# A change to a kernel

A Trainium2 kernel in raw Bass. Each change is traced through the code before it is run; then its result is given, and at the end why.

## The inputs

From the reference program:

~~~python
D_MODEL = 1024
BATCH = 1
SEQ = 128
DEPTH = 2
DEC_BATCH = 1
DEC_SEQ = 256
PAST_LEN = 128
GRID_W = 64
EPS = 1e-6
ROPE_BASE = 10000.0
N_EVEN = (DEPTH + 1) // 2
N_ODD = DEPTH // 2
DA_HEADS = 4
DA_DIM = 64
DA_WIDTH = DA_HEADS * 2 * DA_DIM
Q_BLOCK = 128
GLA_HEADS = 4
GLA_DK = 64
GLA_DV = 128
GLA_WIDTH = GLA_HEADS * GLA_DV
GLA_GATE_RANK = 16
GLA_TAU = 16.0
GLA_CHUNK = 64
MIX_WIDTH = DA_WIDTH + GLA_WIDTH
IN0_WIDTHS = (2 * DA_HEADS * DA_DIM, 2 * DA_HEADS * DA_DIM, DA_HEADS * 2 * DA_DIM,
              GLA_HEADS * GLA_DK, GLA_HEADS * GLA_DK, GLA_HEADS * GLA_DV, GLA_HEADS * GLA_DV,
              2 * GLA_GATE_RANK)
IN0_WIDTH = sum(IN0_WIDTHS)
S5_GROUP_CH = 16
S5_GROUPS = D_MODEL // S5_GROUP_CH
S5_P = 64
PEER_HEADS = 8
PEER_NKEYS = 128
PEER_N = PEER_NKEYS * PEER_NKEYS
PEER_QDIM = 256
PEER_TOPK = 16
PEER_TOKEN_BLOCK = 128
kernel_name = "hybrid_diffusion_prefix_step"
F32 = jnp.float32
~~~

The reference program's inputs, by name, type and shape:

~~~text
x_prompt: float32 [1, 128, 1024]
x_sample: float32 [1, 256, 1024]
cache_da_k: float32 [1, 1, 128, 8, 64]
cache_da_v: float32 [1, 1, 128, 4, 128]
state_gla: float32 [1, 1, 2, 4, 64, 128]
state_s5: float32 [1, 1, 2, 64, 64, 2]
c: float32 [1, 1024]
c_ctx: float32 [1024]
ada_w: float32 [2, 1024, 6144]
ada_b: float32 [2, 6144]
norm_g: float32 [2, 2, 1024]
final_norm_g: float32 [1024]
mix0_w_in: float32 [1, 1024, 3104]
mix0_w_out: float32 [1, 1024, 1024]
da_lam: float32 [1, 4, 64]
da_subln_g: float32 [1, 128]
gla_gate_up: float32 [1, 2, 16, 256]
gla_gate_bias: float32 [1, 2, 256]
gla_norm_g: float32 [1, 128]
s5_w_in: float32 [1, 1024, 1024]
s5_a_re: float32 [1, 2, 64, 64]
s5_a_im: float32 [1, 2, 64, 64]
s5_log_dt: float32 [1, 2, 64]
s5_b_re: float32 [1, 2, 64, 64, 16]
s5_b_im: float32 [1, 2, 64, 64, 16]
s5_c_re: float32 [1, 2, 64, 16, 64]
s5_c_im: float32 [1, 2, 64, 16, 64]
s5_d: float32 [1, 1024]
s5_w_out: float32 [1, 1024, 2048]
peer_w_query: float32 [2, 1024, 2048]
peer_sub_keys: float32 [2, 8, 2, 128, 128]
peer_u: float32 [2, 16384, 1024]
peer_v: float32 [2, 16384, 1024]
~~~

## The kernel

This version passes the check below. Parts that the changes do not touch are left out, as marked.

~~~python
import math
from contextlib import ExitStack
import numpy as np
import concourse.bass as bass
from concourse import mybir
from concourse.alu_op_type import AluOpType as ALU
ACT = mybir.ActivationFunctionType
F32 = mybir.dt.float32
F32R = mybir.dt.float32r
F16 = mybir.dt.float16
I32 = mybir.dt.int32
U32 = mybir.dt.uint32
X_AXIS = mybir.AxisListType.X
P = 128
D = 1024
KC = D // P
T = 384
# ... lines 18 to 27 left out
NEG = -3.0e38
# ... lines 29 to 35 stand in the diff
NCAND = sum(CAND_LEN)
C_ID, C_ST, C_LEN, C_I16, C_IOTA = 0, 128, 144, 160, 176
C_KEEP = 304
C_ROT, C_MF, C_MB, C_CH, C_COS, C_SIN = 304, 432, 560, 688, 1072, 1328
C_ALL = 1584
def constants():
# ... lines 42 to 61 left out
    row = (pos // 64).astype(np.float32)[:, None] * inv
# ... lines 63 to 69 left out
        self.nc, self.sems, self.name, self.mem = nc, sems, name, ExitStack()
# ... lines 71 to 74 left out
    def sb(self, name, shape, dt=F32):
        return self.mem.enter_context(self.nc.sbuf_tensor(f"{self.name}_{name}", shape, dt))
    def ps(self, name, shape):
        return self.mem.enter_context(self.nc.psum_tensor(f"{self.name}_{name}", shape, F32))
    def sem(self, name):
        return self.sems.new(f"{self.name}_{name}")
# ... lines 81 to 91 left out
    def __init__(self, eng, sem, base=0):
        self.eng, self.sem, self.base, self.n = eng, sem, base, 0
# ... lines 94 to 99 left out
def r32(ap):
    return ap.bitcast(F32R)
def hi_part(nc, out, x):
    return nc.vector.tensor_copy(r32(out), x)
def lo_part(nc, out, x, hi):
    return nc.vector.tensor_tensor(r32(out), x, hi, ALU.subtract)
def modulation(nc, sems, cx, d, sp5, y, first):
    NW = 3
    N = EARLY_MODS // 4
    with Stage(nc, sems, "mod") as s:
        w = s.sb("w", [P, NW, KC, 512])
        bias, cond, sg, row = s.sb("bias", [P, EARLY_MODS]), s.sb("cond", [P, KC, 2]), s.sb("sg", [P, KC, 2]), s.sb("row", [P, NW, 512])
# ... lines 112 to 117 left out
        xloaded, squared, added, meant, rooted = (s.sem(x) for x in ("x_loaded", "squared", "squares_added", "meant", "rooted"))
# ... lines 119 to 200 left out
                def add(a, b):
                    return nc.vector.tensor_tensor(y[:, KC + a], y[:, KC + a], y[:, KC + b], ALU.add)
# ... lines 203 to 231 left out
    N, SPLIT = 3, 2
# ... lines 233 to 235 left out
        self.loaded, self.high, self.split = [s.sem(f"w{i}_loaded") for i in range(self.N)], s.sem("high"), s.sem("split")
    def load(self, sp, i):
        sp.dma_start(self.raw[i], self.tiles[i]).then_inc(self.loaded[i], 16)
# ... lines 239 to 416 left out
def norm(nc, sems, cx, name, hi, lo, layer=0, which=0, m=None, gate=None, final=None):
    with Stage(nc, sems, name) as s:
        sq, root, rstd, h = s.sb("sq", [P, KC, T]), s.sb("root", [P, T]), s.sb("rstd", [P, T]), s.sb("h", [P, KC, T])
        ss = s.ps("ss", [P, T])
        ready, squared, summed, rooted, own, stored = (s.sem(x) for x in ("x_ready", "squared", "summed", "rooted", "dve", "stored"))
        with nc.Block() as block:
            @block.tensor
            def _(pe):
                for k in range(KC):
                    pe.wait_ge(squared, k + 1)
                    mm = pe.matmul(ss[:], cx.ones[:], sq[:, k], start=k == 0, stop=k == KC - 1)
                mm.then_inc(summed, 1)
            @block.scalar
            def _(act):
                for k in range(KC):
                    act.wait_ge(ready, k + 1)
                    nc.scalar.activation(sq[:, k], cx.x[:, k], ACT.Square).then_inc(squared, 1)
                act.wait_ge(summed, 1)
                nc.scalar.activation(root[:], ss[:], ACT.Sqrt, bias=cx.eps[:, 0:1], scale=1.0 / D).then_inc(rooted, 1)
# ... lines 436 to 468 left out
                def _(sp):
                    sp.wait_ge(stored, KC)
                    sp.dma_start(final, h[:]).then_inc(ready, 16)
                    sp.wait_ge(ready, KC + 16)
class Norm:
    def __init__(self, nc, s, cx, hi, lo, layer, which, sq, h, root, rstd):
        self.nc, self.cx, self.hi, self.lo, self.layer, self.which = nc, cx, hi, lo, layer, which
        self.sq, self.h, self.root, self.rstd = sq, h, root, rstd
        self.squared, self.summed, self.rooted, self.inverted = (s.sem(f"n_{x}") for x in ("squared", "summed", "rooted", "inverted"))
        self.scaled, self.shifted, self.high, self.ready = (s.sem(f"n_{x}") for x in ("scaled", "shifted", "high", "ready"))
# ... lines 479 to 487 left out
        nc, cx = self.nc, self.cx
# ... lines 489 to 504 left out
        nc, cx = self.nc, self.cx
# ... lines 506 to 515 left out
        nc, cx = self.nc, self.cx
# ... lines 517 to 525 left out
class Rows:
    AHEAD = 2
    def __init__(self, nc, s, cx, d, first, n, at, silu, ring, used):
        self.nc, self.cx, self.d, self.first, self.n, self.at = nc, cx, d, first, n, at
        self.silu, self.ring, self.spare = silu, ring, used
        self.filled, self.used = s.sem("silu_loaded"), s.sem("row_used")
        self.loaded = [s.sem(f"row{b}_loaded") for b in range(self.AHEAD)]
    def begin(self, sp, kept=True):
        sp.dma_start(self.silu, self.d["silu" if kept else "cond_rows"]).then_inc(self.filled, 16)
    def load(self, sp, i):
        if i >= self.AHEAD:
            sp.wait_ge(self.used, i - self.AHEAD + 1)
        sp.dma_start(self.ring[:, i % self.AHEAD], self.d["ada_rows"][self.first + i]).then_inc(self.loaded[i % self.AHEAD], 16)
    def products(self, dve, i):
        b = i % self.AHEAD
        dve.wait_ge(self.loaded[b], i // self.AHEAD * 16 + 16)
        if i:
            dve.wait_ge(self.used, i)
        else:
            dve.wait_ge(self.filled, 16)
        for c, out in ((0, self.spare), (1, self.ring[:, b])):
            ins = self.nc.vector.scalar_tensor_tensor(out, self.ring[:, b], 1.0, self.silu[:, c], ALU.mult, ALU.mult,
                                                      accum_out=self.cx.modT[:, self.at + i, c:c + 1])
        ins.then_inc(self.used, 1)
# ... lines 550 to 556 stand in the diff
        acc, tr = s.ps("acc", [P, NW, 512]), s.ps("tr", [P, 2, 512])
        with Stage(nc, sems, "nrm") as x:
            h = x.sb("h", [P, KC, T])
            x.sb("free", [P, KC, T])
        with Stage(nc, sems, "row") as x:
            silu, ring, spare, vt = x.sb("silu", [P, 2, D]), x.sb("ring", [P, Rows.AHEAD, D]), x.sb("spare", [P, D]), x.sb("vt", [P, 2, T])
            x.sb("rest", [P, 2 * KC * T - 5 * D - 2 * T])
        loaded = [s.sem(f"w{i}_loaded") for i in range(NW)]
        high, split, summed, copied = (s.sem(x) for x in ("high", "split", "summed", "copied"))
        turned, placed, tables = s.sem("v_turned"), s.sem("v_placed"), s.sem("tables_loaded")
        sig, rsilu, rstored = s.sem("sigmoid"), s.sem("silu_rows"), s.sem("silu_rows_stored")
        nm = Norm(nc, s, cx, hi, lo, 0, 0, y, h, None, None)
        rows = Rows(nc, s, cx, d, 0, IN_ROWS, EARLY_MODS, silu[:], ring[:], spare[:])
        def raw(i):
            return first.raw[i] if i < First.N else w[:, i % NW]
        with nc.Block() as block:
            @block.sync
            def _(sp):
                for i in range(First.N, N):
# ... lines 576 to 578 left out
                    if i == NW + 2:
                        sp.wait_ge(nm.ready, KC)
                        rows.begin(sp, kept=False)
                    if i == NW + 6:
                        sp.wait_ge(rsilu, 1)
                        sp.dma_start(d["silu"], silu[:]).then_inc(rstored, 16)
                        rows.load(sp, 0)
                        rows.load(sp, 1)
                    if i == 12:
# ... lines 588 to 595 stand in the diff
            @block.tensor
            def _(pe):
                def product(i):
# ... lines 599 to 606 left out
                    for k in range(KC):
                        if i == 0:
                            pe.wait_ge(nm.ready, k + 1)
# ... lines 610 to 662 left out
            def _(dve):
                def low(i):
# ... lines 665 to 670 left out
                for i in range(First.SPLIT, N):
# ... lines 672 to 682 left out
                        chain.inner(dve, 0)
# ... lines 684 to 691 stand in the diff
    def __init__(self, nc, sems, layer):
        self.nc, self.layer = nc, layer
        with Stage(nc, sems, f"pq{layer}") as s:
            self.ur, self.uh, self.ul = (s.sb(x, [P, 2, KC, P]) for x in ("ur", "uh", "ul"))
            self.sum, self.last = s.sb("sum", [P, T]), s.sb("last", [P, T])
            self.loaded = [s.sem(f"q{b}_loaded") for b in range(2)]
            self.high, self.low, self.squared, self.added = (s.sem(f"q_{x}") for x in ("high", "low", "squared", "added"))
    def load(self, sp, d, b):
        src = d["w_query"][self.layer, b:b + 1]
        sp.dma_start(self.ur[:, b], src.rearrange("a p k m -> p (a k) m")).then_inc(self.loaded[b], 16)
# ... lines 702 to 721 stand in the diff
        s.sb("first", [P, 2 * First.SPLIT * KC * P])
# ... lines 723 to 725 left out
        acc, sq = s.ps("acc", [P, NW, 512]), s.sb("sq", [P, Ahead.RING, T])
        silu, ring, spare = s.sb("silu", [P, 2, D]), s.sb("ring", [P, Rows.AHEAD, D]), s.sb("spare", [P, D])
        bias, normg, one = s.sb("bias", [P, IN_ROWS + OUT_ROWS]), s.sb("normg", [P, KC]), s.sb("one", [P, KC, 2])
        loaded = [s.sem(f"w{i}_loaded") for i in range(NW)]
        high, split, summed, updated = (s.sem(x) for x in ("high", "split", "summed", "x_updated"))
        small, own = s.sem("small_loaded"), s.sem("dve")
        rows = Rows(nc, s, cx, d, IN_ROWS, OUT_ROWS, EARLY_MODS + IN_ROWS, silu[:], ring[:], spare[:])
        def raw(i):
            return first.raw[i] if i < First.N else w[:, i % NW]
        with nc.Block() as block:
            @block.sync
            def _(sp):
                def load(i):
                    if i >= NW + First.N:
                        sp.wait_ge(split, i - NW - First.SPLIT + 1)
                    sp.dma_start(w[:, i % NW], d["w_out0"][i]).then_inc(loaded[i % NW], 16)
# ... lines 742 to 757 left out
            def _(dve):
                st = Steps(dve, own)
                def low(i):
# ... lines 761 to 776 left out
                biased(0, IN_ROWS)
                for i in range(N):
                    if i + First.SPLIT < N:
# ... lines 780 to 791 stand in the diff
                for i in range(N):
# ... lines 793 to 806 left out
            def _(act):
                def high_part(i):
# ... lines 809 to 815 left out
                    nc.scalar.activation(r32(wh[u]), raw(i), ACT.Copy).then_inc(high, 1)
# ... lines 817 to 821 left out
                for i in range(N):
                    if i + NW < N:
                        high_part(i + NW)
                    if 2 <= i < 4:
# ... lines 826 to 837 stand in the diff
        w, wh, wl = (s.sb(x, [P, NW, KC, P]) for x in ("w", "wh", "wl"))
        g, sg, m, sq = s.sb("g", [P, KC, T]), s.sb("sg", [P, 2, T]), s.sb("m", [P, 2, T]), s.sb("sq", [P, Ahead.RING, T])
        acc = s.ps("acc", [P, NW, 512])
        loaded = [s.sem(f"w{i}_loaded") for i in range(NW)]
        high, split, summed, updated = (s.sem(x) for x in ("high", "split", "summed", "x_updated"))
        gelud, ghigh, ready, sig, gated, kept = (s.sem(x) for x in ("gelu", "gelu_high", "inputs_ready", "sigmoid", "gated", "states_stored"))
        with nc.Block() as block:
            @block.sync
            def _(sp):
                for i in range(N):
                    if i >= NW:
                        sp.wait_ge(split, i - NW + 1)
                    sp.dma_start(w[:, i % NW], d["s5_w_out"][i // 2 + i % 2 * KC]).then_inc(loaded[i % NW], 16)
                    if i == NW:
                        for b in range(2):
                            ahead.load(sp, d, b)
                sp.dma_start(d["new_s5"], fin).then_inc(kept, 16)
                sp.wait_ge(kept, 16)
            @block.vector
            def _(dve):
                def low(i):
# ... lines 859 to 863 left out
                def pair(k):
                    dve.wait_ge(sig, k + 1)
                    nc.vector.tensor_tensor(m[:, k % 2], acc[:, 2 * k % NW, 0:T], sg[:, k % 2], ALU.mult).then_inc(gated, 1)
                    dve.wait_ge(gated, k + 1)
# ... lines 868 to 871 left out
                for k in range(KC):
# ... lines 873 to 875 left out
                    lo_part(nc, lo[:, k], g[:, k], hi[:, k]).then_inc(ready, 1)
                    if k == KC // 2:
                        low(0)
                for i in range(1, N):
# ... lines 880 to 886 stand in the diff
                for i in range(N):
                    u = i % NW
                    pe.wait_ge(split, i + 1)
                    if i >= NW:
                        if i % 2 == 0:
                            pe.wait_ge(gated, i // 2 - 1)
# ... lines 893 to 895 left out
                    for k in range(KC):
                        if i == 0:
                            pe.wait_ge(ready, k + 1)
# ... lines 899 to 903 left out
            def _(act):
# ... lines 905 to 914 left out
                for k in range(KC):
# ... lines 916 to 918 left out
                    if k >= 2:
                        act.wait_ge(gated, k - 1)
# ... lines 921 to 923 left out
                    if 2 <= k < 4:
# ... lines 925 to 936 stand in the diff
        rot = s.ps("rot", [P, 4, 512])
        a, b = s.sb("a", [P, 4, LS]), s.sb("b", [P, 4, LS])
        turned, own = s.sem("turned"), s.sem("dve")
        with nc.Block() as block:
            @block.sync
            def _(sp):
                cache.load(sp, d)
            @block.tensor
            def _(pe):
                for j in range(8):
                    if j >= 4:
                        pe.wait_ge(own, 3 * (j - 3))
                    pe.matmul(rot[:, j % 4, 0:LS], cx.const0[:, C_ROT - C_KEEP:C_ROT - C_KEEP + P], y[:, j, TP:T], start=True, stop=True).then_inc(turned, 1)
            @block.vector
            def _(dve):
                for j in range(8):
                    dve.wait_ge(turned, j + 1)
                    nc.vector.tensor_tensor(a[:, j % 4], y[:, j, TP:T], cx.const0[:, C_COS - C_KEEP:C_COS - C_KEEP + LS], ALU.mult).then_inc(own, 1)
                    nc.vector.tensor_tensor(b[:, j % 4], rot[:, j % 4, 0:LS], cx.const0[:, C_SIN - C_KEEP:C_SIN - C_KEEP + LS], ALU.mult).then_inc(own, 1)
                    dve.wait_ge(own, 3 * j + 2)
                    nc.vector.tensor_tensor(y[:, j, TP:T], a[:, j % 4], b[:, j % 4], ALU.add).then_inc(own, 1)
def attention(nc, sems, cx, d, y, v, o, cache):
# ... lines 959 to 962 left out
    with Stage(nc, sems, "att") as s:
# ... lines 964 to 966 left out
        mx, nm, den, rd, rl = (s.sb(n, [P, 2, 2]) for n in ("mx", "nm", "den", "rd", "rl"))
# ... lines 968 to 977 left out
            def _(sp):
                sp.dma_start(d["new_v"], v[:, 0, 0, :]).then_inc(out, 16)
                sp.wait_ge(kcopied, 1)
                sp.dma_start(d["new_k"], kn[:]).then_inc(out, 16)
                sp.wait_ge(out, 32)
# ... lines 983 to 1099 left out
    def load(self, sp, d):
        sp.dma_start(self.lp[:], d["da_lam"]).then_inc(self.attention, 16)
        sp.dma_start(self.ck[:], d["cache_k"]).then_inc(self.attention, 16)
        sp.dma_start(self.cv[:], d["cache_v"]).then_inc(self.attention, 16)
        sp.dma_start(self.gu[:], d["gate_up"]).then_inc(self.gla, 16)
        sp.dma_start(self.gb[:], d["gate_bias"]).then_inc(self.gla, 16)
        sp.dma_start(self.s0[:], d["state_gla"]).then_inc(self.gla, 16)
        sp.dma_start(self.ga[:], d["subln_g"]).then_inc(self.gla, 16)
        sp.dma_start(self.gg[:], d["gla_g"]).then_inc(self.gla, 16)
# ... lines 1109 to 1119 left out
        S = s.sb("S", [P, X, NCH, P])
# ... lines 1121 to 1129 left out
        gated, biased, own = s.sem("gates"), s.sem("biased"), s.sem("dve")
# ... lines 1131 to 1133 left out
        chosen, squared, summed, rooted, inverted, spread = (s.sem(x) for x in ("selectors", "squared", "summed", "rooted", "inverted", "spread"))
        normed, high, gate = s.sem("normed"), s.sem("high"), s.sem("sigmoid")
# ... lines 1136 to 1139 left out
        rows = lambda hh: slice(64 * hh, 64 * hh + 64)
        with nc.Block() as block:
            @block.sync
            def _(sp):
                for i in range(First.N):
                    first.load(sp, i)
                sp.wait_ge(folded, len(steps))
                sp.dma_start(d["new_gla"], sf[:]).then_inc(stored, 16)
                sp.wait_ge(stored, 16)
# ... lines 1149 to 1317 left out
                def gates(hp):
                    dve.wait_ge(squared, hp + 2)
                    for hh in range(2):
                        h = 2 * hp + hh
                        st.done(vec.scalar_tensor_tensor(o[:, h], o[:, h], gg[:, 0:1], sg[:, h], ALU.mult, ALU.mult))
# ... lines 1323 to 1415 left out
CT = 8
# ... lines 1417 to 1429 stand in the diff
def slots(eng, emit, looped=True):
# ... lines 1431 to 1448 left out
class Slot:
    def __init__(self, first, i):
        self.first, self.i, self.n = first, i, i * 2 + first
    def place(self, ahead=0):
        at = self.first % RING + ahead
        if at < 0 or at >= RING:
            at %= RING
# ... lines 1456 to 1458 left out
    def turn(self, ahead):
# ... lines 1460 to 1466 stand in the diff
        self.bc = s.sb("bc", [P, 2, 4, QP, GC])
        self.tab = s.sb("tab", [P, 2, 5 * QP * CH])
        self.out, self.part = s.sb("out", [P, 2, 2, QUAD, P]), s.sb("part", [P, QUAD, P])
# ... lines 1470 to 1476 stand in the diff
            sp.wait_ge(self.built, 4 * self.OPS * (q - 1))
        sp.dma_start(self.bc[:, b], self.d["s5_bc"][q]).then_inc(self.loaded[b], 16)
        sp.dma_start(self.tab[:, b, 0:3 * n], self.d["s5_tab"][:, q * 3 * n:(q + 1) * 3 * n]).then_inc(self.loaded[b], 16)
# ... lines 1480 to 1486 stand in the diff
                sp.wait_ge(self.built, self.OPS * (u + 1))
                sp.dma_start(self.d["s5_wv"][u], self.out[:, u % 2]).then_inc(self.stored, 16)
    def operations(self, dve, n):
        for i in range(self.UNITS * self.OPS):
            if self.slot_of(i) == n:
                self.operation(dve, i)
    def operation(self, dve, i):
# ... lines 1494 to 1520 left out
        if o == 5:
            dve.wait_ge(self.built, self.OPS * u + 5)
            ins = v.tensor_tensor(im, im, part, ALU.subtract if kind else ALU.add)
        ins.then_inc(self.built, 1)
def peer(nc, sems, cx, d, layer, ahead):
    with Stage(nc, sems, f"peer{layer}") as s:
        hi, lo = s.sb("hi", [P, KC, T]), s.sb("lo", [P, KC, T])
        acc = s.ps("acc", [P, 2 * NT, 512])
        with Stage(nc, sems, f"pe{layer}") as s2:
            mix_experts(nc, s2, cx, d, layer, hi, lo, acc, ahead)
        add_experts(nc, sems, cx, f"ad{layer}", layer, acc)
def mix_experts(nc, s, cx, d, layer, hi, lo, acc, ahead):
    ur, uh, ul = ahead.ur, ahead.uh, ahead.ul
    s.sb("tables", [P, 3 * 2 * KC * P])
# ... lines 1535 to 1541 stand in the diff
        sc2 = x.sb("sc2", [P, 2, NT, NKEYS])
        v16, ix = x.sb("v16", [P, TH, 2, TOPK]), x.sb("ix", [P, TH, 2, TOPK], U32)
        ixf, dx = x.sb("ixf", [P, TH, 2, TOPK], F16), x.sb("dx", [P, TH, 2, TOPK], F16)
        cand, cand2 = x.sb("cand", [P, TH, NCAND]), x.sb("cand2", [P, TH, NCAND])
        top, pos = x.sb("top", [P, TH, TOPK]), x.sb("pos", [P, TH, TOPK], U32)
        posd, bd, row = x.sb("posd", [P, T, 2], F16), x.sb("bd", [P, T, 2], F16), x.sb("row", [P, T], F16)
        ex, den, pick = x.sb("ex", [P, TH, TOPK]), x.sb("den", [P, TH]), x.sb("pick", [P, 3, T])
        with Stage(nc, s.sems, f"sc{layer}") as y:
            sc = y.sb("sc", [P, J, NT, NKEYS])
        with Stage(nc, s.sems, f"dec{layer}") as y:
# ... lines 1552 to 1558 stand in the diff
        if layer == 0:
            silu, mrow, spare = x.sb("silu", [P, 2, D]), x.sb("mrow", [P, ROWS_AHEAD, D]), x.sb("spare", [P, D])
            bias, normg, one = x.sb("bias", [P, LATE_MODS]), x.sb("normg", [P, 2, KC]), x.sb("one", [P, 2, KC, 2])
# ... lines 1562 to 1567 left out
    if layer == 0:
        silu_loaded, late_loaded, row_used = s.sem("silu_loaded"), s.sem("late_loaded"), s.sem("row_used")
        row_loaded = [s.sem(f"row{b}_loaded") for b in range(ROWS_AHEAD)]
    keys_loaded = s.sem("keys_loaded")
    uload, vload, gload = ([s.sem(f"{k}{b}_loaded") for b in range(2)] for k in "uvg")
    uhigh, ulow, uhigh2, ulow2 = (s.sem(x) for x in ("u_high", "u_low", "u_high2", "u_low2"))
# ... lines 1574 to 1579 stand in the diff
    gates_dram = d["gates"]
    with nc.Block() as block:
        @block.sync
        def _(sp):
            def table(block, b):
                src = d["peer_u"][layer, bass.ds(block, 1)]
                sp.dma_start(ur[:, b], src.rearrange("a p (k m) -> p (a k) m", k=KC)).then_inc(uload[b], 16)
# ... lines 1587 to 1595 left out
            with sp.Fori(1, J // 2) as i:
                for b in range(2):
# ... lines 1598 to 1603 stand in the diff
                    table(i * 2 + b, b)
            for n in range(LOW + 2, RING + 2):
                if n == RING - 2:
# ... lines 1607 to 1609 left out
                if n == RING:
                    sp.wait_ge(gst1, 16 * NT)
                    gate(0, 0)
# ... lines 1613 to 1618 stand in the diff
                    sp.wait_ge(ulow2, z.n + (RING - LOW + 1))
                    table(z.n + (RING + 2), b)
# ... lines 1621 to 1627 left out
                if layer == 0:
                    if z.n == ROWS_FROM - ROWS_AHEAD:
# ... lines 1630 to 1642 stand in the diff
        def _(pe):
            def product(m, b, low, base, whole=False, first=False):
                pe.wait_ge(drained, m + 1)
                o = bank[:, b, 0:T]
                for k in range(KC):
                    if k % (KC // 2) == 0:
                        if whole:
                            if k == 0:
                                pe.wait_ge(low, base)
                        else:
                            pe.wait_ge(low, base + k // (KC // 2))
                    if first:
                        pe.wait_ge(nm.ready, k + 1)
# ... lines 1656 to 1670 left out
            def gates(c):
                pe.wait_ge(hot, c + 1)
                if c >= 3:
                    pe.wait_ge(evacd, c - 2)
                for e in range(CT):
                    o = acc[:, 2 * (c % 3) + e // 4, (e % 4) * P:(e % 4 + 1) * P]
                    pe.matmul(o, o1[:, c % 2, e], oh[:, c % 2, e], start=True, stop=False)
                    mm = pe.matmul(o, o1[:, c % 2, e], ol[:, c % 2, e], start=False, stop=True)
                mm.then_inc(gated, 1)
# ... lines 1680 to 1699 left out
            mm.then_inc(turned, 1)
# ... lines 1701 to 1708 stand in the diff
            def slot(z):
# ... lines 1710 to 1723 left out
        def _(act):
            copy = ACT.Copy
            def high(m, b, turn, sem=uhigh):
# ... lines 1727 to 1781 left out
            for n in range(FIRST):
                if n == FIRST // 2:
                    act.wait_ge(sub, 1)
                    nc.scalar.activation(ex[:], ex[:], ACT.Exp).then_inc(expd, 1)
# ... lines 1786 to 1799 stand in the diff
                act.wait_ge(valued, z.n + (ahead + 1))
                nc.scalar.activation(r32(vh[:, b]), vr[:, b], copy).then_inc(vhigh, 1)
            def gated_high(z, ahead):
# ... lines 1803 to 1805 left out
                nc.scalar.activation(r32(wh[:, b]), A[:, z.place(ahead), :].rearrange("p a t -> p (a t)"), copy).then_inc(whigh, 1)
# ... lines 1807 to 1814 left out
            def slot(z):
# ... lines 1816 to 1829 left out
        def _(pool):
            pool.sem_inc(ulow, 4 + 4)
            with pool.Fori(1, (J + LOW) // 2) as i:
                for b in range(2):
                    for a, h in enumerate(HALVES):
                        pool.wait_ge(uhigh, i * 4 + 2 * b + a + 1)
                        nc.gpsimd.tensor_tensor(r32(ul[:, b, h]), ur[:, b, h], uh[:, b, h], ALU.subtract).then_inc(ulow, 1)
        @block.vector
        def _(dve):
# ... lines 1839 to 1870 left out
            def table_low(n, b):
                dve.wait_ge(uhigh2, n - LOW + 1)
                lo_part(nc, ul[:, b], ur[:, b], uh[:, b]).then_inc(ulow2, 1)
# ... lines 1874 to 1954 left out
            for n in between:
# ... lines 1956 to 1961 stand in the diff
            st.done(v.tensor_tensor(gld[:], g, ghd[:], ALU.subtract))
            st.settle()
            dve.wait_ge(taken, 2)
            twos = [P, CT, P // 2, 2]
# ... lines 1966 to 1968 left out
            def one_hots(c):
                b = c % 2
                def each(x):
                    return x[:, c * CT:(c + 1) * CT, :].unsqueeze(2).to_broadcast(twos)
                if c >= 2:
                    dve.wait_ge(gated, c - 1)
                v.tensor_tensor(in_twos(eq[:, b]), numbers, each(i2d), ALU.is_equal).then_inc(compared, 1)
                v.tensor_tensor(in_twos(o1[:, b]), numbers, each(i1d), ALU.is_equal)
                dve.wait_ge(compared, c + 1)
# ... lines 1978 to 1988 stand in the diff
                dve.wait_ge(drained, z.n + (ahead + J + 3))
                a = A[:, z.place(ahead), :].rearrange("p a t -> p (a t)")
                v.tensor_tensor(a, a, gr[:, b].rearrange("p h c -> p (h c)"), ALU.mult).then_inc(applied, 1)
            def value_low(z, ahead):
                b = (z.first + ahead) % 2
                dve.wait_ge(vhigh, z.n + (ahead + 1))
                lo_part(nc, vl[:, b], vr[:, b], vh[:, b]).then_inc(vlow, 1)
            def gated_low(z, ahead):
                b = (z.first + ahead) % 2
                dve.wait_ge(whigh, z.n + (ahead + 1))
                lo_part(nc, wl[:, b], A[:, z.place(ahead), :].rearrange("p a t -> p (a t)"), wh[:, b]).then_inc(wlow, 1)
# ... lines 2000 to 2002 left out
            dve.wait_ge(evacd, CHUNKS)
            v.memset(acc[:], 0.0)
            for n in range(LAST + 1, RING - 1):
                table_low(n, n % 2)
            value_low(start, 0)
            table_low(RING - 1, 1 - RING % 2)
# ... lines 2009 to 2024 stand in the diff
                m = cx.modT[:, 2 * MODS - LATE_MODS:]
                st.done(v.tensor_tensor(m, m, bias[:].unsqueeze(2).to_broadcast([P, LATE_MODS, 2]), ALU.add))
                st.settle()
                for h in range(2):
                    st.done(v.tensor_scalar(one[:, h], cx.mod(1, 3 * h + 1), 1.0, None, ALU.add))
                st.settle()
                for h in range(2):
                    st.done(v.tensor_tensor(cx.scale[:, 1, h], one[:, h], normg[:, h].unsqueeze(2).to_broadcast([P, KC, 2]), ALU.mult))
# ... lines 2033 to 2042 stand in the diff
                    gated_low(z, 1)
                if z.has(RING + 1):
                    table_low(z.n + (RING + 1), 1 - z.first % 2)
            slots(dve, slot, looped=layer > 0)
def add_experts(nc, sems, cx, name, layer, acc):
    with Stage(nc, sems, name) as s:
        out = s.sb("out", [P, NT, D])
        tr = s.ps("tr", [P, 2, 512])
        copied, turned, added = s.sem("copied"), s.sem("turned"), s.sem("added")
        with nc.Block() as block:
            @block.scalar
            def _(act):
                for n in range(2 * NT):
                    nc.scalar.activation(out[:, n // 2, (n % 2) * 512:(n % 2 + 1) * 512], acc[:, n, :], ACT.Copy).then_inc(copied, 1)
            @block.tensor
            def _(pe):
                for n in range(2 * NT):
                    pe.wait_ge(copied, n + 1)
                    if n >= 2:
                        pe.wait_ge(added, n - 1)
                    for j in range(4):
                        mm = pe.transpose(tr[:, n % 2, j * P:(j + 1) * P], out[:, n // 2, (4 * (n % 2) + j) * P:(4 * (n % 2) + j + 1) * P], cx.ident)
                    mm.then_inc(turned, 1)
            @block.vector
            def _(dve):
                for n in range(2 * NT):
                    t = n // 2
                    dve.wait_ge(turned, n + 1)
                    for j in range(4):
                        k = 4 * (n % 2) + j
                        x = cx.x[:, k, t * P:(t + 1) * P]
                        ins = nc.vector.scalar_tensor_tensor(x, tr[:, n % 2, j * P:(j + 1) * P], cx.mod(layer, 5)[:, k, min(t, 1):min(t, 1) + 1], x, ALU.mult, ALU.add)
                    ins.then_inc(added, 1)
# ... lines 2076 to 2082 left out
CP, CS = TP // CH, (T - TP) // CH
SLOTS = CP + CS + 2
# ... lines 2085 to 2101 left out
        nm = Norm(nc, s, cx, hi, lo, 1, 0, y, h, root[:], rstd[:])
# ... lines 2103 to 2110 left out
            def _(sp):
                for i in range(NW):
                    sp.dma_start(w[:, i], d["s5_w_in"][i]).then_inc(loaded[i], 16)
                sp.dma_start(E[:].rearrange("p r n m -> p (r n m)"), d["s5_tab"][:, S5Tables.KEPT:]).then_inc(tabled, 16)
                sp.dma_start(par.tab.all, d["s5_tab"][:, 0:S5Tables.KEPT]).then_inc(kept, 16)
                sp.dma_start(par.dskip[:], d["s5_d"]).then_inc(kept, 16)
                sp.dma_start(par.masks[:], d["s5_masks"]).then_inc(kept, 16)
                for i in range(NW, KC):
                    sp.wait_ge(split, i - NW + 1)
                    sp.dma_start(w[:, i % NW], d["s5_w_in"][i]).then_inc(loaded[i % NW], 16)
                sp.wait_ge(kept, 48)
# ... lines 2122 to 2244 left out
        S = s.sb("S", [P, 2, 2, 2, W2])
# ... lines 2246 to 2264 left out
                def load(n, b, kind, to, sem):
                    for dr in range(2):
                        src = d["s5_wv"][bass.ds(n * 4 + (2 * kind + dr), 1)]
                        sp.dma_start(to[:, b, :, dr * QUAD:(dr + 1) * QUAD, :].rearrange("p r g m -> p r (g m)"),
                                     src.rearrange("a p r g m -> p (a r) (g m)")).then_inc(sem[b], 16)
# ... lines 2270 to 2468 left out
class Context:
    def mod(self, layer, j):
        return self.modT[:, layer * MODS + j * KC:layer * MODS + (j + 1) * KC, :]
class S5Parameters:
    def __init__(self, s):
# ... lines 2474 to 2476 left out
        self.pre, self.post = s.sb("pre", [P, KC, 2, QP, SLOTS]), s.sb("post", [P, KC, 2, QP, SLOTS])
# ... lines 2478 to 2486 stand in the diff
        fin = g.sb("fin", [P, 2, NPD])
        cx.ident = cx.const[:, C_ID:C_ID + P]
        with Stage(nc, sems, "l0") as s:
# ... lines 2490 to 2493 left out
            with Stage(nc, sems, "s5t") as s2, Stage(nc, sems, "fw") as s3:
# ... lines 2495 to 2498 left out
            with Stage(nc, sems, "o0") as s2:
# ... lines 2500 to 2539 left out
    rows = i["ada_w"].transpose(0, 2, 1).reshape(2 * MODS, P, D)
# ... lines 2541 to 2546 left out
    low = np.zeros((D, 2 * P), np.float32)
# ... lines 2548 to 2576 left out
def kernel(**inputs):
# ... lines 2578 to 2581 left out
    d = {k: nc.dram_tensor(f"in_{k}", a.shape, F32, kind="ExternalInput").ap() for k, a in arrays.items()}
    d.update({k: nc.dram_tensor(f"out_{k}", s, F32, kind="ExternalOutput").ap() for k, s in OUTS.items()})
# ... lines 2584 to 2589 stand in the diff
    y = r["out_y"].transpose(2, 1, 0).reshape(T, D)
# ... lines 2591 to 2598 left out
~~~

## The check

Each version is built for the chip and then run in the instruction-level simulator with its race detector on. The run must end, and the outputs must be finite and agree with the reference within bounds. A version can fail by a data race, a semaphore race, a deadlock, NaN or inf, wrong values, a read of memory that it has not written, or a refusal by the build. The simulator fills memory that was never written with NaN and refuses most reads of bytes that still belong to an earlier tile.

## Change 1, to the kernel above

~~~diff
--- before.py
+++ after.py
@@ -29,7 +29,7 @@
 GATE_SCALE = 1024.0
 MODS = 6 * KC
 EARLY_MODS = 2 * KC
-IN_ROWS, OUT_ROWS = 2 * KC, KC
+IN_ROWS, OUT_ROWS = 2 * KC + 2, KC - 2
 LATE_MODS = 2 * MODS - EARLY_MODS - IN_ROWS - OUT_ROWS
 CAND_LEN = [TOPK // (a + 1) for a in range(TOPK)]
 CAND_START = [sum(CAND_LEN[:a]) for a in range(TOPK)]
@@ -550,7 +550,7 @@
 def mix_input(nc, sems, cx, d, w_dram, hi, lo, y, v, tab, chain, first):
     NW = 3
     NY, NV = 18, 8
-    N = NY + NV
+    N, WITH = NY + NV, 2 * KC
     with Stage(nc, sems, "in0") as s:
         w = s.sb("w", [P, NW, KC, P])
         wh, wl = ([a[:, i] for i in range(First.SPLIT)] + [s.sb(f"{x}{i}", [P, KC, P])[:] for i in range(First.SPLIT, NW)] for x, a in (("wh", first.hi), ("wl", first.lo)))
@@ -588,8 +588,10 @@
                         sp.dma_start(cx.const0[:], d["consts"][:, C_KEEP:C_ALL]).then_inc(tables, 16)
                         sp.wait_ge(chain.made, 1)
                         sp.dma_start(d["s5_tab"], tab.all).then_inc(tab.stored, 16)
-                    if i >= N - IN_ROWS + 2:
-                        rows.load(sp, i - (N - IN_ROWS))
+                    if i >= N - WITH + 2:
+                        rows.load(sp, i - (N - WITH))
+                for i in range(WITH, IN_ROWS):
+                    rows.load(sp, i)
                 sp.wait_ge(rstored, 16)
                 sp.wait_ge(tab.stored, 16)
                 sp.wait_ge(tables, 16)
@@ -684,8 +686,10 @@
                     if i == 9:
                         chain.inner(dve, 1)
                         dve.sem_inc(chain.made, 1)
-                    if i >= N - IN_ROWS:
-                        rows.products(dve, i - (N - IN_ROWS))
+                    if i >= N - WITH:
+                        rows.products(dve, i - (N - WITH))
+                for i in range(WITH, IN_ROWS):
+                    rows.products(dve, i)
 class Ahead:
     SIZE = 3 * 2 * KC * P + 2 * T
     RING = 3
@@ -702,20 +706,20 @@
     def high_part(self, act, b):
         act.wait_ge(self.loaded[b], 16)
         self.nc.scalar.activation(r32(self.uh[:, b]), self.ur[:, b], ACT.Copy).then_inc(self.high, 1)
-    def low_part(self, pool, b):
-        pool.wait_ge(self.high, b + 1)
-        self.nc.gpsimd.tensor_tensor(r32(self.ul[:, b]), self.ur[:, b], self.uh[:, b], ALU.subtract).then_inc(self.low, 1)
+    def low_part(self, dve, b):
+        dve.wait_ge(self.high, b + 1)
+        lo_part(self.nc, self.ul[:, b], self.ur[:, b], self.uh[:, b]).then_inc(self.low, 1)
     def square(self, act, k, x, sq):
         out = self.last[:] if k == KC - 1 else sq[:, k % self.RING]
         if self.RING <= k < KC - 1:
             act.wait_ge(self.added, max(1, k - self.RING))
         self.nc.scalar.activation(out, x, ACT.Square).then_inc(self.squared, 1)
-    def add(self, pool, k, sq):
-        pool.wait_ge(self.squared, k + 1)
+    def add(self, dve, k, sq):
+        dve.wait_ge(self.squared, k + 1)
         if k > 1:
-            pool.wait_ge(self.added, k - 1)
+            dve.wait_ge(self.added, k - 1)
         a = sq[:, 0] if k == 1 else self.sum[:]
-        self.nc.gpsimd.tensor_tensor(self.sum[:], a, sq[:, k % self.RING], ALU.add).then_inc(self.added, 1)
+        self.nc.vector.tensor_tensor(self.sum[:], a, sq[:, k % self.RING], ALU.add).then_inc(self.added, 1)
 def mix_output(nc, sems, cx, d, hi, lo, first, ahead):
     NW, N = 4, KC
     with Stage(nc, sems, "out0") as s:
@@ -780,12 +784,18 @@
                         low(i + First.SPLIT)
                     if i:
                         residual(i - 1)
-                    rows.products(dve, i)
+                    if i < OUT_ROWS:
+                        rows.products(dve, i)
+                    if i >= 3:
+                        ahead.add(dve, i - 2, sq)
+                    if 4 <= i < 6:
+                        ahead.low_part(dve, i - 4)
                 dve.wait_ge(rows.used, OUT_ROWS)
                 biased(IN_ROWS, IN_ROWS + OUT_ROWS)
                 st.done(nc.vector.tensor_scalar(one[:], cx.mod(0, 4), 1.0, None, ALU.add))
                 st.settle()
                 st.done(nc.vector.tensor_tensor(cx.scale[:, 0, 1], one[:], normg[:].unsqueeze(2).to_broadcast([P, KC, 2]), ALU.mult))
+                ahead.add(dve, KC - 2, sq)
                 residual(N - 1)
             @block.tensor
             def _(pe):
@@ -826,12 +836,6 @@
                         act.wait_ge(split, First.N - First.SPLIT)
                         ahead.high_part(act, i - 2)
                     square(i)
-            @block.gpsimd
-            def _(pool):
-                for k in range(1, KC - 1):
-                    if 3 <= k < 5:
-                        ahead.low_part(pool, k - 3)
-                    ahead.add(pool, k, sq)
 def scan_output(nc, sems, cx, d, scanned, hi, lo, fin, ahead):
     NW, N = 4, 2 * KC
     with Stage(nc, sems, "out1") as s:
@@ -880,7 +884,12 @@
                     low(i)
                     if i >= 4 and i % 2 == 0:
                         pair(i // 2 - 2)
+                    if i >= 7 and i % 2 == 1:
+                        ahead.add(dve, (i - 5) // 2, sq)
+                    if 9 <= i < 11:
+                        ahead.low_part(dve, i - 9)
                 pair(KC - 2)
+                ahead.add(dve, KC - 2, sq)
                 pair(KC - 1)
             @block.tensor
             def _(pe):
@@ -925,12 +934,6 @@
                         ahead.high_part(act, k - 2)
                     act.wait_ge(updated, k + 1)
                     ahead.square(act, k, cx.x[:, k], sq)
-            @block.gpsimd
-            def _(pool):
-                for k in range(1, KC - 1):
-                    if 4 <= k < 6:
-                        ahead.low_part(pool, k - 4)
-                    ahead.add(pool, k, sq)
 def rope(nc, sems, cx, d, y, cache):
     LS = T - TP
     with Stage(nc, sems, "rope") as s:
@@ -1417,13 +1420,17 @@
 CHUNKS = T // CT
 HALF = P // 2
 PARTS = T // HALF
-GROUP = 3
+GROUPS = [3 if g % 6 == 2 else 2 for g in range(22)]
+SPANS = [range(sum(GROUPS[:g]), sum(GROUPS[:g + 1])) for g in range(22)]
 LOW = 10
 FIRST, HOLD, TAIL = 16, 2, 4
 ROWS_AHEAD = 2
-ROWS_FROM = 34
+ROWS_FROM, ROWS_HALF = 34, 84
+def row_slot(row):
+    whole = ROWS_HALF - ROWS_FROM
+    return ROWS_FROM + row if row < whole else ROWS_HALF + 2 * (row - whole)
 GATED = FIRST + HOLD
-LAST = GATED + CHUNKS // GROUP
+LAST = GATED + len(SPANS)
 RING = LAST + TAIL
 SOON = 32
 REST = (NKEYS - SOON) // 2
@@ -1460,7 +1467,7 @@
         return self.i + (self.first + ahead) // 2
 class Builds:
     UNITS, OPS = 4 * KC, 6
-    THREES, TWOS, LAST_SLOT = ROWS_FROM, ROWS_FROM + 6, ROWS_FROM + 6 + (24 * KC - 18) // 2
+    STARTS = ((0, ROWS_FROM, 3), (90, ROWS_FROM + 30, 2), (130, ROWS_HALF + 12, 2))
     SIZE = 2 * 4 * 8 * 16 + 2 * 5 * 8 * 8 + 2 * 2 * 4 * P + 4 * P
     def __init__(self, nc, s, d):
         self.nc, self.d = nc, d
@@ -1470,7 +1477,8 @@
         self.loaded = [s.sem(f"bc{b}_loaded") for b in range(2)]
         self.built, self.stored = s.sem("builds"), s.sem("builds_stored")
     def slot_of(self, op):
-        return self.THREES + op // 3 if op < 18 else self.TWOS + (op - 18) // 2
+        first, slot, each = [x for x in self.STARTS if x[0] <= op][-1]
+        return slot + (op - first) // each
     def load(self, sp, q):
         b, n = q % 2, QP * CH
         if q >= 2:
@@ -1480,7 +1488,7 @@
         sp.dma_start(self.tab[:, b, 3 * n:5 * n], self.d["s5_tab"][:, 3 * KC * n + q * 2 * n:3 * KC * n + (q + 1) * 2 * n]).then_inc(self.loaded[b], 16)
     def transfers(self, sp, n):
         for q in range(KC):
-            if n == (self.THREES - 2 if q < 2 else self.slot_of(4 * self.OPS * (q - 1) - 1) + 1):
+            if n == (ROWS_FROM - 2 if q < 2 else self.slot_of(4 * self.OPS * (q - 1) - 1) + 1):
                 self.load(sp, q)
         for u in range(self.UNITS):
             if n == self.slot_of(self.OPS * (u + 1) - 1) + 1:
@@ -1535,7 +1543,7 @@
     A = s.sb("A", [P, RING, T])
     nm = Norm(nc, s, cx, hi, lo, layer, 1, A[:, 0:KC], A[:, KC:2 * KC], A[:, 2 * KC], A[:, 2 * KC + 1])
     ss = acc[:, 2, 0:T]
-    i1d, i2d, ghd, gld = (s.sb(x, [P, T, 2], F16) for x in ("i1", "i2", "gh", "gl"))
+    (i1d, i2d, ghd, gld), eq = cx.chosen, cx.equal
     warm = s.sb("warm", [P, 1])
     with Stage(nc, s.sems, f"ret{layer}") as x:
         keys, q = x.sb("keys", [P, J, NKEYS]), x.sb("q", [P, 2, T])
@@ -1552,7 +1560,7 @@
             ge, pr = y.sb("ge", [P, T, TOPK], F16), y.sb("pr", [P, T, TOPK], F16)
     with Stage(nc, s.sems, f"gate{layer}") as x:
         stg = x.sb("stg", [P, 2, NKEYS, HALF])
-        o1, eq, oh, ol = (x.sb(k, [P, 2, CT, P], F16) for k in ("o1", "eq", "oh", "ol"))
+        o1, oh, ol = (x.sb(k, [P, 2, CT, P], F16) for k in ("o1", "oh", "ol"))
     with Stage(nc, s.sems, f"val{layer}") as x:
         vr, vh, vl = (x.sb(k, [P, 2, D]) for k in ("vr", "vh", "vl"))
         gr = x.sb("gr", [P, 2, 2 * NT, HALF])
@@ -1574,6 +1582,7 @@
     scored, drained, keyed, kcopied = (s.sem(x) for x in ("scored", "drained", "keyed", "keys_copied"))
     own, sub, expd, picked, turned, taken = (s.sem(x) for x in ("dve", "cand_sub", "exp", "picked", "turned", "taken"))
     compared, hot, gated, evacd = (s.sem(x) for x in ("compared", "one_hots", "gated", "gates_copied"))
+    xkept, xback = s.sem("x_kept"), s.sem("x_back")
     gst0, gst1, gst2 = (s.sem(x) for x in ("gates_stored0", "gates_stored1", "gates_stored2"))
     applied, vhigh, vlow, whigh, wlow, valued = (
         s.sem(x) for x in ("gates_applied", "v_high", "v_low", "w_high", "w_low", "valued"))
@@ -1598,6 +1607,8 @@
                     sp.wait_ge(ulow, i * 4 + 2 * b + 2)
                     src = d["w_query"][layer, bass.ds(i * 2 + b, 1)]
                     sp.dma_start(ur[:, b], src.rearrange("a p k m -> p (a k) m")).then_inc(uload[b], 16)
+            sp.wait_ge(nm.ready, KC)
+            sp.dma_start(d["x_kept"], cx.x[:]).then_inc(xkept, 16)
             with sp.Fori(0, (LOW + 2) // 2) as i:
                 for b in range(2):
                     sp.wait_ge(ulow, i * 4 + 2 * (J + b) + 2)
@@ -1613,6 +1624,8 @@
                     gate(1, 1)
                 sp.wait_ge(ulow2, n - 2 - LOW + 1)
                 table(n, n % 2)
+            sp.wait_ge(gated, CHUNKS)
+            sp.dma_start(cx.x[:], d["x_kept"]).then_inc(xback, 16)
             def slot(z):
                 b = z.first % 2
                 if z.has(RING + 2):
@@ -1630,13 +1643,13 @@
                         sp.dma_start(silu[:], d["silu"]).then_inc(silu_loaded, 16)
                         sp.dma_start(bias[:], d["ada_b"].rearrange("p l j -> p (l j)")[:, 2 * MODS - LATE_MODS:]).then_inc(late_loaded, 16)
                         sp.dma_start(normg[:], d["norm_g"][:, 2:4]).then_inc(late_loaded, 16)
-                    row = z.n + ROWS_AHEAD - ROWS_FROM
-                    if 0 <= row < LATE_MODS:
+                    for row in (r for r in range(LATE_MODS) if row_slot(r) - ROWS_AHEAD == z.n):
                         if row >= ROWS_AHEAD:
                             sp.wait_ge(row_used, row - ROWS_AHEAD + 1)
                         sp.dma_start(mrow[:, row % ROWS_AHEAD], d["ada_rows"][IN_ROWS + OUT_ROWS + row]).then_inc(row_loaded[row % ROWS_AHEAD], 16)
                     builds.transfers(sp, z.n)
             slots(sp, slot, looped=layer > 0)
+            sp.wait_ge(xback, 16)
             if layer == 0:
                 sp.wait_ge(builds.stored, 16 * Builds.UNITS)
         @block.tensor
@@ -1701,8 +1714,8 @@
             for n in range(FIRST, GATED):
                 late(n)
             for n in range(GATED, LAST):
-                for u in range(GROUP):
-                    gates((n - GATED) * GROUP + u)
+                for c in SPANS[n - GATED]:
+                    gates(c)
                 late(n)
             for n in range(LAST, RING):
                 late(n)
@@ -1786,14 +1799,15 @@
                     nc.scalar.activation(warm[:], cx.eps[:], ACT.Gelu_apprx_tanh)
                 early(n)
             act.wait_ge(turned, 1)
+            act.wait_ge(xkept, 16)
             for k, dst in ((0, i1d), (1, i2d)):
                 nc.scalar.activation(dst[:], acc[:, 2 + k, 0:T].unsqueeze(2).to_broadcast([P, T, 2]), copy).then_inc(taken, 1)
             for n in range(FIRST, GATED):
                 early(n)
             for n in range(GATED, LAST):
                 early(n)
-                for u in range(GROUP):
-                    gates((n - GATED) * GROUP + u)
+                for c in SPANS[n - GATED]:
+                    gates(c)
             def value_high(z, ahead):
                 b = (z.first + ahead) % 2
                 act.wait_ge(vload[b], z.turn(ahead) * 16 + 16)
@@ -1956,6 +1970,7 @@
                 table_low(n, n % 2)
             table_low(FIRST, FIRST % 2)
             dve.wait_ge(turned, 1)
+            dve.wait_ge(xkept, 16)
             g = acc[:, 4, 0:T].unsqueeze(2).to_broadcast([P, T, 2])
             st.done(v.tensor_copy(ghd[:], g))
             st.settle()
@@ -1978,11 +1993,11 @@
                 v.tensor_tensor(in_twos(oh[:, b]), in_twos(eq[:, b]), each(ghd), ALU.mult)
                 v.tensor_tensor(in_twos(ol[:, b]), in_twos(eq[:, b]), each(gld), ALU.mult).then_inc(hot, 1)
             table_low(GATED - 1, 1 - GATED % 2)
-            for c in range(CHUNKS):
-                one_hots(c)
-                if c % GROUP == 1:
-                    n = GATED + c // GROUP
-                    table_low(n, n % 2)
+            for n in range(GATED, LAST):
+                for c in SPANS[n - GATED]:
+                    one_hots(c)
+                    if c == SPANS[n - GATED][1]:
+                        table_low(n, n % 2)
             def apply(z, ahead):
                 b = (z.first + ahead) % 2
                 dve.wait_ge(gload[b], z.turn(ahead) * 16 + 16)
@@ -2009,16 +2024,18 @@
             apply(start, 0)
             gated_low(start, 0)
             table_low(RING, RING % 2)
-            def modulate(row):
+            def modulate(row, cs):
                 dve.wait_ge(row_loaded[row % ROWS_AHEAD], row // ROWS_AHEAD * 16 + 16)
                 if row:
                     dve.wait_ge(row_used, row)
                 else:
                     dve.wait_ge(silu_loaded, 16)
-                for c, out in ((0, spare[:]), (1, mrow[:, row % ROWS_AHEAD])):
+                for c in cs:
+                    out = mrow[:, row % ROWS_AHEAD] if c else spare[:]
                     ins = v.scalar_tensor_tensor(out, mrow[:, row % ROWS_AHEAD], 1.0, silu[:, c], ALU.mult, ALU.mult,
                                                  accum_out=cx.modT[:, 2 * MODS - LATE_MODS + row, c:c + 1])
-                ins.then_inc(row_used, 1)
+                if c:
+                    ins.then_inc(row_used, 1)
             def modulated():
                 dve.wait_ge(row_used, LATE_MODS)
                 dve.wait_ge(late_loaded, 32)
@@ -2033,10 +2050,14 @@
             def slot(z):
                 if z.has(1):
                     apply(z, 1)
-                    if layer == 0 and 0 <= z.n - ROWS_FROM < LATE_MODS:
-                        modulate(z.n - ROWS_FROM)
-                    if layer == 0 and z.n == ROWS_FROM + LATE_MODS:
-                        modulated()
+                    if layer == 0:
+                        for row in range(LATE_MODS):
+                            if z.n < ROWS_HALF and row_slot(row) == z.n:
+                                modulate(row, (0, 1))
+                            elif row_slot(row) >= ROWS_HALF and row_slot(row) in (z.n, z.n - 1):
+                                modulate(row, (z.n - row_slot(row),))
+                        if z.n == row_slot(LATE_MODS - 1) + 2:
+                            modulated()
                     if layer == 0:
                         builds.operations(dve, z.n)
                     value_low(z, 1)
@@ -2478,9 +2499,12 @@
         self.uc = s.sb("uc", [P, 2 * NPAIR, SLOTS + 1])
 def build(nc, d):
     sems = Semaphores(nc)
+    cx = Context()
+    with Stage(nc, sems, "gates") as g:
+        cx.chosen = [g.sb(x, [P, T, 2], F16) for x in ("i1", "i2", "gh", "gl")]
+        cx.equal = g.sb("eq", [P, 2, CT, P], F16)
     with Stage(nc, sems, "g") as g:
-        cx = Context()
-        cx.const, cx.x = g.sb("const", [P, C_KEEP]), g.sb("x", [P, KC, T])
+        cx.x, cx.const = g.sb("x", [P, KC, T]), g.sb("const", [P, C_KEEP])
         cx.modT, cx.scale = g.sb("modT", [P, 2 * MODS, 2]), g.sb("scale", [P, 2, 2, KC, 2])
         cx.ones, cx.eps, cx.finalg = g.sb("ones", [P, P]), g.sb("eps", [P, 1]), g.sb("finalg", [P, KC])
         cx.iota, cx.decode = g.sb("iota", [P, P], F16), g.sb("decode", [P, 48], F16)
@@ -2584,6 +2608,7 @@
     d["s5_tab"] = nc.dram_tensor("s5_tab", (P, S5Tables.KEPT + S5Tables.ROT), F32).ap()
     d["silu"] = nc.dram_tensor("silu", (P, 2, D), F32).ap()
     d["s5_wv"] = nc.dram_tensor("s5_wv", (Builds.UNITS, P, 2, QUAD, P), F32).ap()
+    d["x_kept"] = nc.dram_tensor("x_kept", (P, KC, T), F32).ap()
     d["gates"] = nc.dram_tensor("gates", (2 * NT, P, NKEYS, P // 2), F32).ap()
     build(nc, d)
     r = run_bass_kernel_spmd(nc, [{f"in_{k}": a for k, a in arrays.items()}], core_ids=[0]).results[0]
~~~

### Trace

**Step 1, the hunks.**
- Constants: `IN_ROWS, OUT_ROWS` become 18 and 6, sum 24 as before; `LATE_MODS` stays 96-16-24 = 56.
- `mix_input`: `WITH` = 16 paces rows in the weight loop; rows 16 and 17 follow the loop on `sp` and `dve`.
- `Ahead.low_part` and `Ahead.add` move from GpSimd to VectorE; both GpSimd blocks go.
- `mix_output`, `scan_output`: calls placed in the DVE loops; `products` guarded by `OUT_ROWS`.
- `GROUP` becomes `GROUPS`/`SPANS`; `LAST`, `RING` and so `A` change.
- `Builds.STARTS`, `row_slot`, `modulate(row, cs)`: new timetable.
- `i1d, i2d, ghd, gld, eq` become `cx.chosen, cx.equal`, allocated in a closed stage under `cx.x`; `x_kept` in DRAM with `xkept`, `xback` saves and restores `x`.

**Step 2, input rows.** N = 26. `sp` loads rows 0 and 1 at i = 9, then from i = 12 row i-10, so 2..15; then 16, 17. DVE products run at i = 10 (row 0) through i = 25 (row 15), then 16, 17. Row 17 waits `used` 16, given by row 15. Parity alternates without a gap. In `mix_output`, `first` = 18 and `at` = 16+18 = 34; late rows start at 40. `mod(0, 4)` is columns 32..39, so it spans both stages: 32, 33 are biased by `biased(0, IN_ROWS)` and 34..39 by the second call, before `one` is computed. Sums agree.

The `sp` rows of `mix_output` are left out. Should they still load eight, row 7 would wait `used` 6, which six products supply; nothing there blocks on the printed lines.

**Step 3, `Ahead` in `mix_output`: can DVE and ACT block each other?** DVE i = 3 issues add(1), needing `squared` 2, hence residual(1), issued at i = 2. At i = 7 add(5) needs square(5), hence residual(5) at i = 6, and `added` 2, given at i = 4. square(6) waits `added` 3, given at i = 5. add(6) follows residual(6) and precedes residual(7), which it does not need. low_part(0) at i = 4 needs ACT trip 2, low_part(1) at i = 5 trip 3; these need residual(1) and residual(2) done, and the query load. The load's place is unseen, but low(7) at i = 5 already needed `high` from ACT trip 3, behind `high_part(0)` of trip 2. No cycle appears.

Same-engine hazards: the Trainium skill (VectorE) says its DRAIN does not make a read-after-write safe without a semaphore. `self.sum` is guarded by `dve.wait_ge(self.added, k - 1)`. Ring slots: square(3) overwrites slot 0 after `added` 1, square(4) slot 1 after 1, square(5) slot 2 after 2. All guarded. Operands are SBUF fp32 from partition 0.

**Step 4, `Ahead` in `scan_output`.** pair(k) falls at i = 2k+4, add(k) at 2k+5: i = 7 add(1), after pair(1) at 6; i = 15 add(5), after pair(5) at 14. add(6) follows pair(6). low_part(1) at i = 10 follows pair(3), which waits `sig` 4, given in ACT trip 3. That trip then needs `high_part(1)`; its load was issued at `i == NW` behind `split` 1. Square(6) needs `added` 3, given at i = 11. Every `added` and `low` increment has moved, none is lost: six adds and two lows per stage.

**Step 5, spans.** g = 2, 8, 14, 20 give threes: 4·3 + 18·2 = 48 = CHUNKS. GATED = 18, LAST = 40, RING = 44, even like 38. Group 0: DVE builds chunks 0, 1, then table_low(18); PE runs gates 0, 1 and late(18); chunk 2 waits `gated` 1. Group 2 holds 4, 5, 6, with table_low(20) after 5. The last, n = 39, holds 46 and 47. one_hots(c) needs only PE gate c-2, which never sits behind a late(n) that needs a later table_low. table_low(LAST) is among left-out lines.

**Step 6, space.** `A` grows 6·1536 = 9216 B; four moved arrays free 4·1536 = 6144 B, and `eq` frees 4096 B in the gate stage. There the net is -1024 B; elsewhere +3072 B. Gate now holds 65536 + 3·4096 = 77824 B; `val` in layer 0 is roughly 64 KiB by the printed sizes. The `val` part is partly unseen, so the total cannot be formed. `chosen` and `equal` take 10240 B, inside `x`'s 12288 B if both stages start at one address, so `const` after `x` is not touched.

**Step 7, does anything read `x` while it holds the one-hot tables?** Save: `sp.wait_ge(nm.ready, KC)`, then the DMA with `xkept`. The norm's reads of `x` precede the `ready` increments. Writers: ACT waits `xkept` 16 before `i1d` and `i2d`; DVE waits it before `ghd`; `gld` and `eq` come later on DVE. The full 16 means the data has landed, as the Trainium skill (DMA) states, so the overwriting writes are ordered.

Does `sp` reach the save? It needs `ulow` from Pool and the norm, neither of which needs ACT past `turned`.

Restore: `sp.wait_ge(gated, CHUNKS)`. The last gate waits `hot` 48, put on the `ol` instruction, DVE's last reader of `eq` and `gld`; the earlier `oh` and `o1` precede it on the strict-FIFO DVE queue, and PE itself consumes their results behind that count. The DRAM read follows `xkept` through ACT and DVE. `x_kept` has shape (P, KC, T), so all 12288 B return, and `sp.wait_ge(xback, 16)` ends the queue before `add_experts` reads `cx.x`. No printed reader lies between. Layer 1 rewrites `x_kept` after that wait.

Could the restore wait stall? The preceding table loop waits at n = 45 for `ulow2` 34, table 43, which DVE makes after `evacd` 48. Hence `gated` is already 48.

**Step 8, rows and builds.** Rows 0..49 use slots 34..83; rows 50..55 start at 84, 86, ..., 94, with c = 0 then c = 1 one slot later. Slot 94 has row 55 c = 0, 95 c = 1, 96 `modulated()`. `row_used` rises only with c = 1. Row 52 loads at slot 86 after `row_used` 51, given at 85. `spare` is rewritten only after waiting the previous row's count.

Ops: 0..89 at slots 34..63, 90..129 at 64..83, 130..191 at 96..126. `z.has(1)` admits 126; the last store falls at 127, where the old timetable put it. Loads: q = 2 at slot 42, first used at op 48, slot 50; q = 7 at slot 103, used at op 168, slot 115. Each waits `built` counts from an earlier slot. With three ops a slot, a unit's store precedes reuse of its half by two slots.

**Step 9, weighing.** No fault was found. The riskiest access is the restore over `cx.x`, closed by `sp.wait_ge(gated, CHUNKS)` in front and `sp.wait_ge(xback, 16)` behind. What remains is space in the partly unseen `val` stage and the unseen slot loop with RING = 44. The forecast is a pass.

Verdict before the run: it passes the check (chance of passing: 82 in 100).

### Result

The version passed the check. It also gave the right result on a Trainium2 chip.

## Why change 1 passed

A near version failed with a data race:

~~~text
RaceCondition: Single-core race (core 0)
READ(val0_mrow) without proper synchronization with prior op WRITE(val0_mrow) which is DVE instruction #1737, but this READ is only synchronized with DVE instructions through #1735.
[cut]
~~~

From that version to this one:

~~~diff
--- before.py
+++ after.py
@@ -2055,5 +2055,5 @@
                             if z.n < ROWS_HALF and row_slot(row) == z.n:
                                 modulate(row, (0, 1))
-                            elif z.n >= ROWS_HALF and row_slot(row) in (z.n, z.n - 1):
+                            elif row_slot(row) >= ROWS_HALF and row_slot(row) in (z.n, z.n - 1):
                                 modulate(row, (z.n - row_slot(row),))
                         if z.n == row_slot(LATE_MODS - 1) + 2:
~~~

The place where it could most easily break is the change from whole to half rows at slot 84. `row_slot(49)` is 83, so at `z.n == 83` row 49 runs whole as `modulate(row, (0, 1))`. Its c = 1 product writes over `mrow` in place and raises `row_used` to 50.

At slot 84, row 49 again satisfies `row_slot(row) in (z.n, z.n - 1)`. The passing line keeps it out with `row_slot(row) >= ROWS_HALF`, since 83 is below 84. Only row 50 then runs, with c = 0.

The near version tested `z.n >= ROWS_HALF` instead, which is true at slot 84. It would therefore emit row 49's c = 1 product a second time. That call waits only `row_used` 49, which row 48 gave, and so does not order its read of `mrow` after row 49's own write.

The message reports just that: a READ of `val0_mrow` unsynchronized with a DVE WRITE (#1737) and ordered only through #1735. It does not name the row, but the only call that the differing line adds is row 49's second c = 1 product at slot 84, so the pair is row 49's two c = 1 products. The deciding rule is the one the message shows: a DVE read of what an earlier DVE instruction wrote needs synchronization, and program order on the engine is not enough; a skill page says likewise that the DRAIN does not make a same-engine read-after-write safe. The code shows the wait one short. Even if ordered, the duplicate would multiply by `silu` twice and raise `row_used` once too often (not run).

The trace in hindsight. The forecast was right. Step 8 decided it, recounting rows 0..49 on slots 34..83 and rows 50..55 from slot 84. Step 8 gave the schedule but did not quote the guard that keeps row 49 out of slot 84, the near version's fault; step 7's restore was named riskiest instead. Step 5 left `table_low(LAST)` to unseen lines, step 6 could not form the space total, and step 8 rests on the unseen body of `has`. The pass settles for this program the doubts over space and over the slot loop with RING = 44; the chip run gave the right result too.

To carry over. When a schedule switches from one pace to another, evaluate each guard at the first slot after the switch for the last item of the old pace. An in-place product emitted twice reads its own earlier write; a wait would remove the race but not the wrong value.
